# A change to a kernel

A Trainium2 kernel in raw Bass. Each change is traced through the code before it is run; then its result is given, and at the end why.

## The inputs

From the reference program:

~~~python
D_MODEL = 1024
BATCH = 1
SEQ = 128
DEPTH = 2
DEC_BATCH = 1
DEC_SEQ = 1024
PAST_LEN = 128
GRID_W = 64
N_MIXERS = 2
EXPAND = 2
D_INNER = EXPAND * D_MODEL
N_HEADS = 8
HEAD_DIM = D_INNER // (2 * N_HEADS)
V_DIM = 2 * HEAD_DIM
AXIS_DIM = HEAD_DIM // 2
ROPE_BASE = 10000.0
N_FOURIER_GROUPS = 8
FOURIER_GROUP_DIM = D_INNER // N_FOURIER_GROUPS
N_FOURIER_LAYERS = (DEPTH + 1) // 2
N_ATTN_LAYERS = DEPTH // 2
Q_BLOCK = 128
EPS = 1e-6
LAMBDA_STD = 0.1
kernel_name = 'hybrid_fnet_diffattn_dit_step'
_drawn_inputs = setup_inputs
def setup_inputs(seed: int = 0) -> dict:
    key = jax.random.key(seed)
    ks = jax.random.split(key, 19)
    nrm = jax.random.normal
    f32 = jnp.float32
    return {
        'x_prompt': nrm(ks[0], (BATCH, SEQ, D_MODEL), f32),
        'x_sample': nrm(ks[1], (DEC_BATCH, DEC_SEQ, D_MODEL), f32),
        'cache_k': nrm(ks[2], (DEC_BATCH, N_ATTN_LAYERS, PAST_LEN, N_HEADS, 2 * HEAD_DIM), f32),
        'cache_v': nrm(ks[3], (DEC_BATCH, N_ATTN_LAYERS, PAST_LEN, N_HEADS, V_DIM), f32),
        'c': nrm(ks[4], (DEC_BATCH, D_MODEL), f32),
        'c_ctx': nrm(ks[5], (D_MODEL,), f32),
        'norm_g': 1.0 + 0.01 * nrm(ks[6], (DEPTH, D_MODEL), f32),
        'w_ada': 0.5 * D_MODEL ** -0.5 * nrm(ks[7], (DEPTH, D_MODEL, 3 * D_MODEL), f32),
        'b_ada': 0.01 * nrm(ks[8], (DEPTH, 3 * D_MODEL), f32),
        'w_in_fourier': D_MODEL ** -0.5 * nrm(ks[9], (N_FOURIER_LAYERS, D_MODEL, 2 * D_INNER), f32),
        'w_out_fourier': D_INNER ** -0.5 * nrm(ks[10], (N_FOURIER_LAYERS, D_INNER, D_MODEL), f32),
        'w_in_attn': D_MODEL ** -0.5 * nrm(ks[11], (N_ATTN_LAYERS, D_MODEL, 4 * D_INNER), f32),
        'w_out_attn': D_INNER ** -0.5 * nrm(ks[12], (N_ATTN_LAYERS, D_INNER, D_MODEL), f32),
        'lam_q1': LAMBDA_STD * nrm(ks[13], (N_ATTN_LAYERS, HEAD_DIM), f32),
        'lam_k1': LAMBDA_STD * nrm(ks[14], (N_ATTN_LAYERS, HEAD_DIM), f32),
        'lam_q2': LAMBDA_STD * nrm(ks[15], (N_ATTN_LAYERS, HEAD_DIM), f32),
        'lam_k2': LAMBDA_STD * nrm(ks[16], (N_ATTN_LAYERS, HEAD_DIM), f32),
        'subln_g': 1.0 + 0.01 * nrm(ks[17], (N_ATTN_LAYERS, V_DIM), f32),
        'final_norm_g': 1.0 + 0.01 * nrm(ks[18], (D_MODEL,), f32),
    }
def setup_inputs(seed=0):
    import zlib
    import numpy as np
    out = dict(_drawn_inputs(seed))
    spreads = {}
    factors = {'cache_k': 7.531,
     'cache_v': 6.55,
     'norm_g': 5.907,
     'b_ada': 4.032,
     'lam_q1': 64.0,
     'lam_k1': 64.0,
     'lam_q2': 7.231,
     'lam_k2': 7.907,
     'subln_g': 63.831,
     'final_norm_g': 32.638}
    for name, (base, spread) in spreads.items():
        noise = np.random.default_rng([zlib.crc32(name.encode()), seed]).standard_normal(out[name].shape)
        drawn = base * np.exp(spread * noise) if base else spread * noise
        out[name] = __import__('jax').numpy.asarray(drawn.astype(out[name].dtype))
    for name, factor in factors.items():
        out[name] = (out[name] * factor).astype(out[name].dtype)
    return out
~~~

## The kernel

This version passes the check below. Parts that the changes do not touch are left out, as marked.

~~~python
import math
from contextlib import ExitStack
import numpy as np
import concourse.bass as bass
from concourse import mybir
F32 = mybir.dt.float32
F32R = mybir.dt.float32r
ALU = mybir.AluOpType
ACT = mybir.ActivationFunctionType
AX = mybir.AxisListType
P = 128
D = 1024
# ... lines 13 to 16 left out
CH = 384
NCH = T // CH
# ... lines 19 to 22 left out
UC = 256
PAST = 128
KEYS = NS + PAST
QT = NS // P
# ... lines 27 to 50 left out
class InverseRms:
    def __init__(self, sh, sem, ps, name, first, stop, sum_bank, banks):
        self.sh, self.ps, self.first, self.stop, self.sum_bank, self.banks = sh, ps, first, stop, sum_bank, banks
# ... lines 54 to 62 left out
    def turns(self, pe):
        pe.wait_ge(self.inverted, 1)
        for t in range(self.first, self.stop):
            bank, at = self.banks[(t - self.first) // NCH], t % NCH
            mm = pe.transpose(self.ps[:, bank, at * P:(at + 1) * P], self.sh.rms[:, t:t + 1].to_broadcast([P, P]), self.sh.ident[:, :])
# ... lines 68 to 74 left out
        for k, bank in enumerate(self.banks):
# ... lines 76 to 217 left out
        self.ps = ps
# ... lines 219 to 231 left out
def modulated_gate(nc, sh, fold, x_in, cond, w_ada, b_ada, norm_g, lam_in, subln, final_g, ident, w_src, g_d, w_u):
    with ExitStack() as ctx:
# ... lines 234 to 259 left out
        ps = fold.ps
# ... lines 261 to 320 left out
        def _(sp):
            sp.dma_start(cnd[:], cond).then_inc(cond_in, 16)
            sp.dma_start(wada0[:, 0, :], w_ada[0, 0][:, 0:2 * D]).then_inc(wada0_in[0], 16)
            for dst, src in ((lam4, lam_in), (sh.subln, subln), (sh.final_g, final_g), (sh.ident, ident),
# ... lines 325 to 359 left out
        def _(pe):
# ... lines 361 to 377 left out
            for j in range(2 * DT):
# ... lines 379 to 381 left out
                mm = pe.transpose(ps[:, TURNED, 4 * j:4 * j + 4], rows[:, j * P:(j + 1) * P], sh.ident[0:4, 0:4])
# ... lines 383 to 389 left out
            def spread(c):
# ... lines 391 to 394 left out
                for m in range(NCH):
                    t = NCH * c + m
                    mm = pe.transpose(ps[:, SPREAD[c], m * P:(m + 1) * P], sh.rms[:, t:t + 1].to_broadcast([P, P]), sh.ident[:, :])
                mm.then_inc(rms_spread, 1)
            def turn_sums(group):
# ... lines 400 to 403 left out
                for m in range(4):
                    j, c = (4 * group + m) // 2 % (2 * DT), m % 2
                    mm = pe.transpose(ps[:, sum_bank(group), m * P:(m + 1) * P], weighed[:, c, j * P:(j + 1) * P], sh.ident[:, :])
# ... lines 407 to 714 left out
def project(nc, sh, tiles, x_src, x_stored, rope, out, kept_d, past, ahead, heads):
# ... lines 716 to 734 left out
    with ExitStack() as ctx:
# ... lines 736 to 765 left out
        ps = ctx.enter_context(nc.psum_tensor("p1_ps", [P, 8, BANK], F32))
        Z1, Z2, Z3, Z4, LATE = 0, 1, 2, 4, (5, 6)
        WHOLE = ((Z1, Z2, LATE[0]), (Z3, Z4, LATE[1]))
        SCORE, TURN = 3, 7
# ... lines 770 to 773 left out
        STEPS = [(c, d) for c in range(NCH) for d in range(DT)]
# ... lines 775 to 799 left out
        own_scored, own_maxed, own_expd, own_inverted, own_weighed, own_combined, own_turned = (
            sem(f"own_{n}") for n in ("scored", "maxed", "expd", "inverted", "weighed", "combined", "turned"))
        own_hi, own_lo, own_multiplied, own_squared, own_logged, own_rooted, own_factor, own_scaled, own_back, own_gated = (
            sem(f"own_{n}") for n in ("hi", "lo", "multiplied", "squared", "logged", "rooted", "factor", "scaled",
                                      "back", "gated"))
# ... lines 805 to 814 left out
        def _(sp):
# ... lines 816 to 885 left out
            ahead(sp)
# ... lines 887 to 923 left out
        def _(pe):
# ... lines 925 to 938 left out
            def whole():
                pe.wait_ge(w_lo_done, w_ready(0, 1))
                for m, (c, d) in enumerate(STEPS[:2 * DT]):
# ... lines 942 to 1007 left out
            def own_attention(n, at, drained_ahead):
# ... lines 1009 to 1019 left out
                if at == 5:
# ... lines 1021 to 1023 left out
                    pe.transpose(ps[:, TURN, 0:P], own_e[:, 0, :], sh.ident[:, :]).then_inc(own_turned, 1)
                if at == 6:
                    pe.wait_ge(own_lo, n + 1)
                    pe.wait_ge(drained[s], drained_ahead + 1)
                    for j, (a, x) in enumerate(passes(own_at_hi[:, :], own_at_lo[:, :], v_hi[:, TT - 1, :], v_lo[:, TT - 1, :])):
                        mm = pe.matmul(ps[:, TURN, P:P + UC], a, x, start=(j == 0), stop=(j == 2), skip_group_check=True)
                    mm.then_inc(own_multiplied, 1)
                if at == 8:
                    pe.wait_ge(own_scaled, n + 1)
                    for h in range(2):
                        mm = pe.transpose(ps[:, SCORE, UC + h * P:UC + (h + 1) * P], own_o[:, h * P:(h + 1) * P], sh.ident[:, :])
# ... lines 1035 to 1042 left out
        def _(act):
# ... lines 1044 to 1077 left out
            for d in range(DT):
                act.wait_ge(t_done, 2 * DT + d + 1)
                for tok, which in PIECES:
                    op = act.activation(tiles.late_hi[:, d, tok], tiles.x_late[:, d, tok], ACT.Identity,
                                        bias=sh.mod[:, LAYER, d, which:which + 1])
# ... lines 1083 to 1139 left out
            def own_attention(n, at):
# ... lines 1141 to 1148 left out
                if at == 5:
                    act.wait_ge(own_turned, n + 1)
                    act.copy(own_at_hi[:, :], ps[:, TURN, 0:P]).then_inc(own_hi, 1)
                if at == 6:
                    act.wait_ge(own_multiplied, n + 1)
                    act.activation(own_junk[:, :], ps[:, TURN, P:P + UC], ACT.Square, scale=own_linv[:, 0:1],
# ... lines 1155 to 1159 left out
                if at == 7:
# ... lines 1161 to 1163 left out
                    act.activation(own_o[:, :], ps[:, TURN, P:P + UC], ACT.Identity, scale=own_ofac[:, 0:1]).then_inc(own_scaled, 1)
# ... lines 1165 to 1188 left out
        def _(dve):
            inverse_rms.invert(dve)
            dve.tensor_tensor(d_shift[:, :], sh.mod[:, LAYER, 4:8, 0], sh.mod[:, LAYER, 0:4, 0], ALU.subtract).then_inc(shift_done, 1)
            def norm(d):
# ... lines 1193 to 1195 left out
                for tok, which in PIECES:
                    x = tiles.x_late[:, d, tok]
                    op = dve.scalar_tensor_tensor(x, x, sh.mod[:, LAYER, DT + d, which:which + 1],
                                                  sh.ss[:, 2 * CH + tok.start:2 * CH + tok.stop], ALU.mult, ALU.mult)
                op.then_inc(t_done, 1)
            def low_half(d):
                dve.wait_ge(h_hi_done, 2 * DT + d + 1)
                for tok, which in PIECES:
                    op = dve.scalar_tensor_tensor(tiles.late_lo[:, d, tok], tiles.x_late[:, d, tok],
                                                  sh.mod[:, LAYER, d, which:which + 1],
# ... lines 1206 to 1324 left out
            def own_attention(n, at):
# ... lines 1326 to 1339 left out
                if at == 5:
                    dve.wait_ge(own_hi, n + 1)
                    dve.tensor_tensor(own_at_lo[:, :], ps[:, TURN, 0:P], own_at_hi[:, :].bitcast(F32),
# ... lines 1343 to 1367 left out
def fourier_mix(nc, sh, fold, w_u, w_ny, g_d, y_d, dft_tok, dft_chan, ahead):
    with ExitStack() as ctx:
# ... lines 1370 to 1423 left out
        ps = fold.ps
# ... lines 1425 to 1450 left out
        gated = sem("gated")
        g_in = [sem(f"g_in{s}") for s in range(3)]
        y_out = [nc.alloc_semaphore(f"f_y_out{s}") for s in range(2)]
        sh.heads_stored = [(semaphore, 16 * H // 2) for semaphore in y_out]
# ... lines 1455 to 1494 left out
        def _(sp):
# ... lines 1496 to 1519 left out
            for n in range(H):
# ... lines 1521 to 1524 left out
                if n == H - 2:
                    sp.wait_ge(tok_done, first_piece[H - 1] + 4)
                    ahead(sp)
                sp.wait_ge(gated, n + 1)
# ... lines 1529 to 1532 left out
        def _(pe):
# ... lines 1534 to 1566 left out
            def turn_ny():
                pe.wait_ge(ny_copied, 2)
                for t in range(TILE5):
                    mm = pe.transpose(ps[0:rows(t), NY + 2, H * t:H * t + H], ny_rows[:, token_tile(t)], sh.ident[0:H, 0:H])
# ... lines 1571 to 1591 left out
            def spectra(n):
# ... lines 1593 to 1595 left out
                if n >= 2:
                    pe.wait_ge(gated, n - 1)
# ... lines 1598 to 1699 left out
        def _(dve):
# ... lines 1701 to 1776 left out
            def gate(n):
                s = n % 2
                f, fc = ps[:, 3 + 2 * s:5 + 2 * s, :].rearrange("p a b -> p (a b)"), ps[:, 7, :]
                ya, yb, ga, gb = y[:, s, 0, :], y[:, s, 1, :], g[:, n % 3, 0, :], g[:, n % 3, 1, :]
                def pair(x, begin, step, take):
                    return x[:, begin:begin + 2 * step].rearrange("p (a b) -> p a b", b=step)[:, :, take]
                def turned(x, begin, step, take):
                    return x[:, begin:begin + 2 * step].rearrange("p (a b) -> p a b", b=step)[:, ::-1, take]
                dve.wait_ge(chan_done, n + 1)
                dve.wait_ge(g_in[n % 3], 16 * (n // 3) + 16)
                if n >= 2:
                    dve.wait_ge(y_out[s], 16 * (n // 2))
                step(dve.tensor_tensor(ya[:, 0:NS], f, ga[:, 0:NS], ALU.mult))
                step(dve.tensor_tensor(yb[:, 0:768:767], f[:, 0:768:767], gb[:, 0:768:767], ALU.mult))
                if n + 2 < H:
                    spectrum_lo(n + 2, 0)
                step(dve.tensor_tensor(pair(ya, NS, 64, slice(0, 64)), pair(fc, 2, 69, slice(0, 64)), pair(ga, NS, 64, slice(0, 64)), ALU.mult))
                step(dve.tensor_tensor(pair(yb, NS + 1, 63, slice(0, 63)), turned(fc, 3, 68, slice(0, 63)),
                                  pair(gb, NS + 1, 63, slice(0, 63)), ALU.mult))
                step(dve.tensor_tensor(yb[:, NS:T:127], fc[:, 2:135:132], gb[:, NS:T:127], ALU.mult))
                settle()
                dve.tensor_tensor(ya[0:1, NS + 64:T], fc[0:1, 3:67], ga[0:1, NS + 64:T], ALU.mult)
                dve.tensor_tensor(yb[0:1, NS + 64:T], fc[0:1, 71:135], gb[0:1, NS + 64:T], ALU.mult)
                dve.tensor_tensor(yb[0:1, NS:NS + 1], fc[0:1, 70:71], gb[0:1, NS:NS + 1], ALU.mult)
                dve.tensor_tensor(ya[0:1, 767:768], fc[0:1, 0:1], ga[0:1, 767:768], ALU.mult)
                dve.tensor_tensor(yb[0:1, 0:1], fc[0:1, 69:70], gb[0:1, 0:1], ALU.mult).then_inc(ctx_gated, 1)
                if n + 2 < H:
                    spectrum_lo(n + 2, 1)
                step(dve.tensor_tensor(pair(yb, 1, 511, slice(0, 255)), turned(f, 1, 511, slice(0, 255)),
                                  pair(gb, 1, 511, slice(0, 255)), ALU.mult))
                step(dve.tensor_tensor(pair(yb, 0, 512, slice(256, 512)), turned(f, 0, 512, slice(256, 512)),
                                  pair(gb, 0, 512, slice(256, 512)), ALU.mult))
                if n + 2 < H:
                    spectrum_lo(n + 2, 2)
                settle()
                dve.tensor_tensor(ya[0:1, 512:767], f[0:1, 1:256], ga[0:1, 512:767], ALU.mult)
                dve.tensor_tensor(ya[0:1, 768:NS], f[0:1, 256:512], ga[0:1, 768:NS], ALU.mult)
                dve.tensor_tensor(yb[0:1, 512:NS], f[0:1, 512:NS], gb[0:1, 512:NS], ALU.mult).then_inc(gated, 1)
                if n + 2 < H:
                    spectrum_lo(n + 2, 3)
# ... lines 1817 to 1821 left out
            for n in range(H):
                gate(n)
def out_project(nc, sh, layer, y_src, w_src, x_src, x_dst, tiles, stored, y_out=None, following=None):
    with ExitStack() as ctx:
# ... lines 1826 to 1839 left out
        ps = ctx.enter_context(nc.psum_tensor(f"o{layer}_ps", [P, 8, BANK], F32))
# ... lines 1841 to 1844 left out
        if y_out is not None:
# ... lines 1846 to 1856 left out
        if y_out is not None:
# ... lines 1858 to 1871 left out
        def _(sp):
# ... lines 1873 to 1908 left out
            if y_out is not None:
# ... lines 1910 to 1932 left out
        def _(pe):
# ... lines 1934 to 1970 left out
            if y_out is not None:
# ... lines 1972 to 1980 left out
        def _(act):
# ... lines 1982 to 2016 left out
            for d in range(DT):
# ... lines 2018 to 2022 left out
                if following is not None and d == 4:
                    for c in range(LAST):
                        next_hi(c)
                if following is not None and d == 6:
                    for b in range(2):
                        following.split_hi(act, 0, b)
            if y_out is not None:
                last_rms.root(act)
        @block.vector
        def _(dve):
# ... lines 2033 to 2062 left out
                    y_lo_half(1, e - LAG)
            for e in range(ET - LAG, ET - 1):
                y_lo_half(1, e)
            for c in range(LAST):
                for d in range(DT):
                    evict(c, d)
                    if d == 1:
                        y_lo_half(c + 1, ET - 1)
                for d in range(DT):
                    add(c, d)
                if c == 0:
                    for e in range(ET - 1):
                        y_lo_half(2, e)
            def next_norm(c):
                dve.wait_ge(early_rms.done, c + 1)
                dve.wait_ge(following.x_in[c], 16)
                for d in range(DT):
                    x_next = following.normed(c, d)
                    dve.scalar_tensor_tensor(x_next, x_next, sh.mod[:, layer + 1, DT + d, 0:1], sh.ss[:, chunk(c)],
                                             ALU.mult, ALU.mult).then_inc(following.t_done, 1)
            def next_lo(c):
                for d in range(DT):
                    dve.wait_ge(following.h_hi_done, DT * c + d + 1)
                    dve.scalar_tensor_tensor(following.half(1, c, d), following.normed(c, d),
                                             sh.mod[:, layer + 1, d, 0:1], following.half(0, c, d).bitcast(F32),
                                             ALU.add, ALU.subtract).then_inc(following.h_lo_done, 1)
            def mix(block):
                near, far = [block(k, 0) for k in range(2)], [block(k, 1) for k in range(2)]
                dve.wait_ge(following.h_lo_done, LAST * DT)
                dve.tensor_tensor(near[0], far[0], near[0], ALU.subtract).then_inc(following.t_summed, 1)
                dve.wait_ge(following.t_summed, 1)
                dve.tensor_tensor(far[0], far[1], far[0], ALU.subtract).then_inc(following.t_summed, 1)
                dve.wait_ge(following.t_summed, 2)
                dve.tensor_tensor(far[1], far[1], near[0], ALU.subtract).then_inc(following.t_summed, 1)
                dve.wait_ge(following.t_summed, 3)
                dve.tensor_tensor(near[1], near[1], far[1], ALU.subtract).then_inc(following.t_summed, 1)
            for d in range(DT):
                evict(LAST, d)
                add(LAST, d)
                if following is not None:
                    if d == 2:
                        for c in range(LAST):
                            next_norm(c)
                    if d == 4:
                        for c in range(LAST):
                            next_lo(c)
                    if d == 5:
                        mix(following.block)
                    if d == 6:
                        for b in range(2):
                            following.split_lo(dve, 0, b, b + 1)
                if d == 1:
                    early_rms.invert(dve)
                if y_out is not None and 3 <= d < DT - 1:
                    for k in range(4 * (d - 3), 4 * (d - 2)):
                        c, m = k // DT, k % DT
                        if m == 0:
                            dve.wait_ge(again_in[c], 16)
                            dve.wait_ge(early_rms.done, c + 1)
                        normalise(done_x[:, c, m, :], m, sh.ss[:, chunk(c)])
            if y_out is not None:
                last_rms.invert(dve)
                dve.wait_ge(last_rms.spread, 1)
                for d in range(DT):
                    normalise(x[d], d, ps[:, 1, 0:CH])
def attention(nc, sh, keys_in, g_d, y_d, ahead, following):
    with ExitStack() as ctx:
        def sb(name, shape, dt=F32):
            return ctx.enter_context(nc.sbuf_tensor(f"a_{name}", shape, dt))
        def sem(name):
            return sh.own(nc.alloc_semaphore(f"a_{name}"))
        q, k, v = keys_in.q, keys_in.k, keys_in.v
        def at(name, shape, offset, dt=F32):
            return nc.alloc_sbuf_tensor_at(f"a_{name}", shape, dt, offset=sh.base + offset)
        e = at("e", [P, 2, 2, KEYS], 69632)
        at_hi, at_lo = (at(n, [P, TT, P], 144384 + 4608 * k, F32R) for k, n in enumerate(("at_hi", "at_lo")))
        on = at("on", [P, 2, UC], 153600)
        junk = at("junk", [P, UC], 162816)
        g = at("g", [P, 2, 2, NS], 163840)
        sb("heads", [P, 162304 // 4])
# ... lines 2143 to 2149 stand in the diff
        g_in = [sem(f"g_in{s}") for s in range(2)]
        y_out = [nc.alloc_semaphore(f"a_y_out{s}") for s in range(2)]
        for semaphore, count in sh.values_stored:
            sh.own(semaphore)
        score = sem("score")
        maxed = sem("maxed")
        expd = sem("expd")
        inv_done = sem("inv_done")
        ratio_done = sem("ratio_done")
        combined = sem("combined")
        turned = sem("turned")
        at_hi_done = sem("at_hi_done")
        at_lo_done = sem("at_lo_done")
        av_done = sem("av_done")
        squared = sem("squared")
        logged = sem("logged")
        rooted = sem("rooted")
        factor = sem("factor")
        on_done = sem("on_done")
        o_turned = sem("o_turned")
        gated = sem("gated")
        STEPS = 2 * QT
        GROUPS = [(0, 1, 2, 3), (4, 5, 6, 7), (8,)]
        NG = len(GROUPS)
        def rotations(eng, rotate):
            for pair in range(H // 2):
                last = pair == H // 2 - 1
                for m in range(0 if pair == 0 else 2, STEPS + 2):
                    rotate(pair, m, last)
        def step(i, m, last):
            if m < 0 or (last and m >= STEPS):
                return None
            return i + m // STEPS, m % STEPS
        block = ctx.enter_context(nc.Block())
        @block.sync
        def _(sp):
            def load_g(n, s):
                sp.dma_start(g[:, s], g_d[n][:, :, 0:NS]).then_inc(g_in[s], 16)
            def store(n, s):
                sp.wait_ge(gated, QT * n + QT + 1)
                sp.dma_start(y_d[n][:, :, 0:NS], g[:, s]).then_inc(y_out[s], 16)
            for half in range(2):
                keys_in.load(sp, 1, 1, half)
            load_g(0, 0)
            keys_in.load_values(sp, 1, 1)
            load_g(1, 1)
            for semaphore, count in sh.values_stored:
                sp.wait_ge(semaphore, count)
            with sp.Fori(0, H // 2 - 1) as i:
                for s in range(2):
                    sp.wait_ge(av_done, QT * (2 * i + s + 1))
                    for half in range(2):
                        keys_in.load(sp, 2 * i + 2 + s, s, half)
                    keys_in.load_values(sp, 2 * i + 2 + s, s)
                    store(2 * i + s, s)
                    sp.wait_ge(y_out[s], 16 * i + 16)
                    load_g(2 * i + 2 + s, s)
            ahead(sp)
            for s in range(2):
                store(H - 2 + s, s)
# ... lines 2210 to 2219 stand in the diff
                if t == 0:
                    pe.wait_ge(qk_in[s][half], 96 * i + 96)
# ... lines 2222 to 2229 stand in the diff
                mm.then_inc(score, 1)
            def rotate(pair, m_, last):
                def turn(at_step, n):
                    if at_step is None:
                        return
                    i, m = at_step
                    if n == 0:
                        pe.wait_ge(combined, STEPS * i + m + 1)
                    pe.wait_ge(at_lo_done, NG * (STEPS * i + m) + n + 1)
                    for j, kt in enumerate(GROUPS[n]):
                        mm = pe.transpose(ps[:, TURN, j * P:(j + 1) * P], e[:, m % 2, 0, kt * P:(kt + 1) * P], sh.ident[:, :])
                    mm.then_inc(turned, 1)
                def apply(at_step, n):
                    if at_step is None:
                        return
                    i, m = at_step
                    s = m // QT
# ... lines 2247 to 2253 stand in the diff
                                                          v[s][0][:, kt, :], v[s][1][:, kt, :])):
                            mm = pe.matmul(ps[:, OB, 0:UC], a, x, start=(kt == 0 and j == 0),
                                           stop=(kt == TT - 1 and j == 2))
                    if n == NG - 1:
                        mm.then_inc(av_done, 1)
                def turn_o(at_step):
                    if at_step is None:
# ... lines 2261 to 2268 stand in the diff
                if last and m_ > STEPS:
# ... lines 2270 to 2278 stand in the diff
            scores((0, 0), 0)
            rotations(pe, rotate)
        @block.scalar
        def _(act):
            act.sem_inc(expd, 2)
            act.sem_inc(gated, 1)
            act.sem_inc(at_lo_done, 1)
            act.preload_act_table_set("natural_log_exp_and_others")
            def rotate(pair, m_, last):
                def exponential(at_step, half):
                    if at_step is None:
                        return
                    i, m = at_step
                    act.wait_ge(maxed, 2 * (STEPS * i + m) + half + 1)
                    act.activation(split3(e[:, m % 2, half, :]), ps[:, 3 * half:3 * half + 3, 0:CH], ACT.Exp, bias=nmax[:, m % 2, half:half + 1],
                                   scale=1.0, accum_out=lsum[:, m % 2, half:half + 1]).then_inc(expd, 1)
                def high_half(at_step, n):
                    if at_step is None:
                        return
                    i, m = at_step
                    tiles = GROUPS[n]
                    act.wait_ge(turned, NG * (STEPS * i + m) + n + 1)
                    act.copy(at_hi[:, tiles[0]:tiles[-1] + 1, :].rearrange("p a b -> p (a b)"),
                             ps[:, TURN, 0:len(tiles) * P]).then_inc(at_hi_done, 1)
                def mean_square(at_step):
                    if at_step is None:
                        return
                    i, m = at_step
                    s, n = m % 2, STEPS * i + m + 1
                    act.wait_ge(av_done, n)
                    act.activation(junk[:, :], ps[:, OB, 0:UC], ACT.Square, scale=linv[:, s, 0:1],
                                   accum_out=osum[:, s:s + 1]).then_inc(squared, 1)
                    act.wait_ge(squared, n)
                    act.activation(olog[:, s:s + 1], osum[:, s:s + 1], ACT.Ln, bias=sh.eps[:, 0:1],
                                   scale=1.0 / UC).then_inc(logged, 1)
                    act.wait_ge(logged, n)
                    act.activation(orstd[:, s:s + 1], olog[:, s:s + 1], ACT.Exp, scale=-0.5).then_inc(rooted, 1)
                def normalise(at_step):
                    if at_step is None:
                        return
                    i, m = at_step
                    act.wait_ge(factor, STEPS * i + m + 1)
                    act.activation(on[:, m % 2, :], ps[:, OB, 0:UC], ACT.Identity,
                                   scale=ofac[:, m % 2:m % 2 + 1]).then_inc(on_done, 1)
                now, ahead = step(pair, m_, last), step(pair, m_ + 1, last)
                back, back2 = step(pair, m_ - 1, False), step(pair, m_ - 2, False)
                if last and m_ > STEPS:
                    back = None
                ending = last and m_ == STEPS
                if ending:
                    following.ahead_w_hi(act, 0)
                    following.first_y_hi(act, 0)
                mean_square(back2)
                normalise(back2)
                high_half(back, 0)
                exponential(now, 1)
                if ending:
                    following.ahead_w_hi(act, 1)
                    following.first_y_hi(act, 1)
                high_half(back, 1)
                high_half(back, 2)
                exponential(ahead, 0)
            act.wait_ge(maxed, 1)
            act.activation(split3(e[:, 0, 0, :]), ps[:, 0:3, 0:CH], ACT.Exp, bias=nmax[:, 0, 0:1],
                           scale=1.0, accum_out=lsum[:, 0, 0:1]).then_inc(expd, 1)
            rotations(act, rotate)
        @block.vector
        def _(dve):
            def rotate(pair, m_, last):
                def maximum(at_step, half):
                    if at_step is None:
                        return
                    i, m = at_step
                    dve.wait_ge(score, 2 * (STEPS * i + m) + half + 1)
                    dve.tensor_reduce(nmax[:, m % 2, half:half + 1], ps[:, 3 * half:3 * half + 3, 0:CH], AX.XY, ALU.max, negate=True).then_inc(maxed, 1)
                def low_half(at_step, n):
                    if at_step is None:
                        return
                    i, m = at_step
                    tiles = GROUPS[n]
                    dve.wait_ge(at_hi_done, NG * (STEPS * i + m) + n + 1)
                    into = at_lo[:, tiles[0]:tiles[-1] + 1, :].rearrange("p a b -> p (a b)")
                    hi = at_hi[:, tiles[0]:tiles[-1] + 1, :].rearrange("p a b -> p (a b)").bitcast(F32)
                    dve.tensor_tensor(into, ps[:, TURN, 0:len(tiles) * P], hi, ALU.subtract).then_inc(at_lo_done, 1)
                def weigh(at_step):
                    if at_step is None:
                        return
                    i, m = at_step
                    s, n = m % 2, STEPS * i + m + 1
                    dve.wait_ge(expd, 2 * n + 2)
                    dve.reciprocal(linv[:, s, :], lsum[:, s, :]).then_inc(inv_done, 1)
                    dve.wait_ge(inv_done, n)
                    dve.tensor_scalar(ratio[:, s:s + 1], lsum[:, s, 0:1], linv[:, s, 1:2], sh.neg_lam[:, 0:1],
                                      ALU.mult, ALU.mult).then_inc(ratio_done, 1)
                def combine(at_step):
                    if at_step is None:
                        return
                    i, m = at_step
                    s, n = m % 2, STEPS * i + m + 1
                    dve.wait_ge(ratio_done, n)
                    dve.scalar_tensor_tensor(e[:, s, 0, 0:KEYS], e[:, s, 1, 0:KEYS], ratio[:, s:s + 1],
                                             e[:, s, 0, 0:KEYS], ALU.mult, ALU.add).then_inc(combined, 1)
                def scale_factor(at_step):
                    if at_step is None:
                        return
                    i, m = at_step
                    s, n = m % 2, STEPS * i + m + 1
                    dve.wait_ge(rooted, n)
                    dve.tensor_tensor(ofac[:, s:s + 1], orstd[:, s:s + 1], linv[:, s, 0:1], ALU.mult).then_inc(factor, 1)
                def gate(at_step):
                    if at_step is None:
                        return
                    i, m = at_step
                    s, t = m // QT, m % QT
                    dve.wait_ge(o_turned, STEPS * i + m + 1)
# ... lines 2394 to 2400 stand in the diff
                if last and m_ > STEPS:
                    back = None
# ... lines 2403 to 2409 stand in the diff
                weigh(now)
                low_half(back, 1)
                if ending:
                    following.first_y_lo(dve, 0)
                maximum(ahead, 0)
                low_half(back, 2)
                if ending:
# ... lines 2417 to 2422 stand in the diff
INPUTS = {
    "xT": (DT, P, T), "cond": (P, DT, 2), "w_ada": (2, DT, P, 3 * D), "b_ada": (P, 2, 3 * DT, 2),
    "norm_g": (P, 2, DT, 2), "lam": (P, 4), "subln": (P, 2), "final_g": (P, DT),
    "w_u": (2, DT, P, 2 * QUAD), "w_ny": (P, DT * H), "w_in0": (H, P, DT * UC), "w_out0": (ET, P, D), "w_in1": (4 * H, P, DT * UC), "w_out1": (ET, P, D),
    "cache_k": (P, H * 2 * PAST), "cache_v": (P, H * UC), "rope": (P, 2, T), "ident": (P, P),
    "dft_tok": (P, TOKC), "dft_chan": (P, CHANC),
}
OUTPUTS = {"yT": (DT, P, T), "new_k": (H, 2, 2, P // 2, NP), "new_v": (H, NP, UC)}
SCRATCH = {
    "g0": (ET, P, T), "y0": (ET, P, T), "x1": (DT, P, T),
    **{f"{what}_{part}": (H, 2, 2, P // 2, T) for what in "qk" for part in ("hi", "lo")},
    **{f"v_{part}": (H, P, TT, UC) for part in ("hi", "lo")},
    **{f"{what}_past_{part}": (P, H * UC) for what in "kv" for part in ("hi", "lo")},
    **{f"kept_{part}": (P, DT // 2, CH) for part in ("hi", "lo")},
    "g1": (ET, P, T), "y1": (ET, P, T),
    "x2": (DT, P, T),
}
def build(nc, a):
    with ExitStack() as ctx:
        sh = Shared()
        sh.semaphores, sh.cleared = [], []
        def sb(name, shape):
            return ctx.enter_context(nc.sbuf_tensor(name, shape, F32))
        sh.ones = sb("ones", [P, P])
        sh.cond = sb("cond_silu", [P, DT, 2])
        sh.bias = sb("ada_bias", [P, 2, 3 * DT, 2])
        sh.norm_g = sb("norm_g_cols", [P, 2, DT, 2])
        sh.ident = sb("ident", [P, P])
        sh.rms = sb("rms", [P, TT])
        sh.eps = sb("eps", [P, 1])
        sh.mod = sb("mod", [P, 2, 3 * DT, 2])
        sh.ss = sb("ss", [P, T])
        sh.neg_lam = sb("neg_lam", [P, 1])
        sh.subln = sb("subln_col", [P, 2])
        sh.final_g = sb("final_g_col", [P, DT])
        sh.base = (nc.sbuf_base + 31) // 32 * 32
        def tiles(x):
            return x.rearrange("(n b) p t -> n p b t", b=2)
        mixed_y = OutTiles(nc, sh, 0)
        with nc.psum_tensor("gf_ps", [P, 8, BANK], F32) as gate_fourier_ps:
            fold = FoldTiles(nc, sh, gate_fourier_ps)
            modulated_gate(nc, sh, fold, a["xT"], a["cond"], a["w_ada"], a["b_ada"], a["norm_g"], a["lam"], a["subln"], a["final_g"],
                           a["ident"], a["w_in0"], a["g0"], a["w_u"])
            sh.close_stage(nc)
            fourier_mix(nc, sh, fold, a["w_u"], a["w_ny"], tiles(a["g0"]), tiles(a["y0"]), a["dft_tok"], a["dft_chan"],
                        lambda eng: mixed_y.load(eng, a["y0"], a["w_out0"]))
        sh.close_stage(nc)
        projected = ProjectTiles(nc, sh, a["w_in1"])
        out_project(nc, sh, 0, a["y0"], a["w_out0"], a["xT"], a["x1"], mixed_y, sh.heads_stored, following=projected)
        sh.close_stage(nc)
        halves = "n c b r t -> n c (b r) t"
        by_part = lambda what, view, **sizes: [a[f"{what}_{part}"].rearrange(view, **sizes) for part in ("hi", "lo")]
        keys_in = HeadTiles(nc, sh, by_part("q", halves), by_part("k", halves),
                            by_part("k_past", "p (n c t) -> n c p t", n=H, c=2), by_part("v", "n p t v -> n p t v"),
                            by_part("v_past", "p (n v) -> n p v", n=H), tiles(a["g1"]), tiles(a["y1"]))
        def first_head(eng):
            for half in range(2):
                keys_in.load(eng, 0, 0, half)
        project(nc, sh, projected, a["x1"], mixed_y.x_out, a["rope"],
                {"new_k": a["new_k"], "new_v": a["new_v"], "g": a["g1"], "scale": sh.subln,
                 **{n: a[n] for what in "qkv" for n in (f"{what}_hi", f"{what}_lo")},
                 **{n: a[n] for what in "kv" for n in (f"{what}_past_hi", f"{what}_past_lo")}},
                [a[f"kept_{part}"] for part in ("hi", "lo")],
                past={"k": a["cache_k"], "v": a["cache_v"]}, ahead=first_head, heads=keys_in)
        sh.close_stage(nc)
        first_y = OutTiles(nc, sh, 1)
        attention(nc, sh, keys_in, tiles(a["g1"]), tiles(a["y1"]), lambda eng: first_y.load(eng, a["y1"], a["w_out1"]), first_y)
        sh.close_stage(nc)
        out_project(nc, sh, 1, a["y1"], a["w_out1"], a["x1"], a["x2"], first_y, sh.heads_stored, y_out=a["yT"])
        sh.close_stage(nc)
def frequencies():
    half = np.arange(NS // 4)
    sample = np.concatenate([2 * half, 2 * half + 1, -2 * (half + 1), -(2 * half + 1)]) % NS
    n = np.arange(NP // 2)
    prompt = np.concatenate([n, -(n + 1)]) % NP
    return sample, prompt
def stored_tokens():
    sample, prompt = frequencies()
    return np.concatenate([sample, NS + prompt])
def channel_pairs():
    c = np.arange(1, P)
    return np.append(c, 0), np.append(UC - c, P)
def tables():
# ... lines 2506 to 2541 left out
    return {"rope": rope.astype(f), "dft_tok": tokm.astype(f), "dft_chan": chan.astype(f), "ident": np.eye(P, dtype=f)}
def pair_order():
    half, axis, f = np.meshgrid(np.arange(2), np.arange(2), np.arange(32), indexing="ij")
# ... lines 2545 to 2551 left out
def layout(i):
    def units(w, order=None):
        w = w.reshape(DT, P, -1, UC)
        if order is not None:
# ... lines 2556 to 2561 left out
    both = lambda v: np.repeat(v[..., None], 2, axis=-1)
# ... lines 2563 to 2610 left out
~~~

## The check

Each version is built for the chip and then run in the instruction-level simulator with its race detector on. The run must end, and the outputs must be finite and agree with the reference within bounds. A version can fail by a data race, a semaphore race, a deadlock, NaN or inf, wrong values, a read of memory that it has not written, or a refusal by the build. The simulator fills memory that was never written with NaN and refuses most reads of bytes that still belong to an earlier tile.

## Change 1, to the kernel above

~~~diff
--- before.py
+++ after.py
@@ -2143,7 +2143,7 @@
         nmax, lsum, linv = (sb(n, [P, 2, 2]) for n in ("nmax", "lsum", "linv"))
         ratio, osum, olog, orstd, ofac = (sb(n, [P, 2]) for n in ("ratio", "osum", "olog", "orstd", "ofac"))
         ps = ctx.enter_context(nc.psum_tensor("a_ps", [P, 8, BANK], F32))
-        TURN, OB = 6, 7
+        TURN, OB, BACK = 6, 7, 3
         following.begin(nc, sh, 1)
         qk_in = [[sh.own(semaphore) for semaphore in pair] for pair in keys_in.arrived]
         v_in = [sh.own(semaphore) for semaphore in keys_in.v_arrived]
@@ -2210,10 +2210,8 @@
             sh.heads_stored = [(y_out[s], 16 * H // 2) for s in range(2)]
         @block.tensor
         def _(pe):
-            def scores(at_step, half, turn_between=None):
+            def scores(at_step, half):
                 if at_step is None:
-                    if turn_between is not None:
-                        turn_between()
                     return
                 i, m = at_step
                 s, t = m // QT, m % QT
@@ -2222,8 +2220,6 @@
                 pe.wait_ge(expd, 2 * (STEPS * i + m) + half + 1)
                 tok = slice(t * P, (t + 1) * P)
                 for j, (a, x) in enumerate(passes(*(x[:, half, tok] for x in q[s]), *(x[:, half, :] for x in k[s]))):
-                    if j == 2 and turn_between is not None:
-                        turn_between()
                     for c in range(NCH):
                         mm = pe.matmul(ps[:, 3 * half + c, 0:CH], a, x[:, c * CH:(c + 1) * CH],
                                        start=(j == 0), stop=(j == 2))
@@ -2247,7 +2243,8 @@
                     if n == 0:
                         if m % QT == 0:
                             pe.wait_ge(v_in[s], 64 * i + 64)
-                        pe.wait_ge(gated, STEPS * i + m + 1)
+                        if STEPS * i + m > 0:
+                            pe.wait_ge(on_done, STEPS * i + m)
                     pe.wait_ge(at_lo_done, NG * (STEPS * i + m) + n + 2)
                     for kt in GROUPS[n]:
                         for j, (a, x) in enumerate(passes(at_hi[:, kt, :], at_lo[:, kt, :],
@@ -2261,8 +2258,9 @@
                         return
                     i, m = at_step
                     pe.wait_ge(on_done, STEPS * i + m + 1)
+                    pe.wait_ge(gated, STEPS * i + m + 1)
                     for h in range(2):
-                        mm = pe.transpose(ps[:, OB, UC + h * P:UC + (h + 1) * P], on[:, m % 2, h * P:(h + 1) * P], sh.ident[:, :])
+                        mm = pe.transpose(ps[:, BACK + h, CH:CH + P], on[:, m % 2, h * P:(h + 1) * P], sh.ident[:, :])
                     mm.then_inc(o_turned, 1)
                 now, ahead = step(pair, m_, last), step(pair, m_ + 1, last)
                 back, back2 = step(pair, m_ - 1, False), step(pair, m_ - 2, False)
@@ -2270,9 +2268,10 @@
                     back = None
                 scores(now, 1)
                 turn(back, 0)
-                scores(ahead, 0, lambda: turn_o(back2))
+                scores(ahead, 0)
                 turn(back, 1)
                 apply(back, 0)
+                turn_o(back2)
                 turn(back, 2)
                 apply(back, 1)
                 apply(back, 2)
@@ -2394,7 +2393,7 @@
                     if t == 0:
                         dve.wait_ge(g_in[s], 16 * i + 16)
                     gt = g[:, s, :, t * P:(t + 1) * P]
-                    dve.tensor_tensor(gt, ps[:, OB, UC:2 * UC].rearrange("p (a b) -> p a b", a=2), gt,
+                    dve.tensor_tensor(gt, ps[:, BACK:BACK + 2, CH:CH + P], gt,
                                       ALU.mult).then_inc(gated, 1)
                 now, ahead = step(pair, m_, last), step(pair, m_ + 1, last)
                 back, back2 = step(pair, m_ - 1, False), step(pair, m_ - 2, False)
@@ -2403,7 +2402,6 @@
                 scale_factor(back2)
                 maximum(now, 1)
                 low_half(back, 0)
-                gate(back2)
                 ending = last and m_ == STEPS
                 if ending:
                     following.ahead_w_lo(dve, 0)
@@ -2417,6 +2415,7 @@
                     following.ahead_w_lo(dve, 1)
                     following.first_y_lo(dve, 1)
                 combine(now)
+                gate(back2)
             dve.wait_ge(score, 1)
             dve.tensor_reduce(nmax[:, 0, 0:1], ps[:, 0:3, 0:CH], AX.XY, ALU.max, negate=True).then_inc(maxed, 1)
             rotations(dve, rotate)
~~~

### Trace

1. The diff, hunk by hunk.
- `BACK = 3`: a new name for PSUM banks 3 and 4, which also hold the half-1 scores (banks 3, 4, 5, columns 0:384).
- `scores` loses `turn_between`: the `turn_o` transposes no longer sit before pass j == 2.
- `apply`, n == 0: the wait on `gated` becomes `on_done >= STEPS*i + m`, skipped at step 0.
- `turn_o`: gains `gated >= STEPS*i + m + 1`; writes `ps[:, BACK + h, 384:512]` in place of bank 7.
- PE order: `turn_o(back2)` moves behind `apply(back, 0)`.
- DVE `gate` reads `ps[:, 3:5, 384:512]`.
- DVE order: `gate(back2)` moves from behind `low_half(back, 0)` to behind `combine(now)`.

2. Shapes and legality. QT = 1024/128 = 8, STEPS = 16, H = 8, so N = 16i + m runs 0 to 63. A bank holds 512 fp32, so `CH:CH + P` = 384:512 ends at the bank's end. Each transpose writes [128, 128] fp32 within one bank. The `gate` input is [128, 2, 128], the shape of `gt`; it is the only PSUM tensor input. Both halves are written by `turn_o` for h = 0, 1 before `o_turned` is raised on the last transpose, and the Trainium skill, "TensorE: Matmul & The Clock Gate", states that matmuls complete in program order. The operands are legal and written before the read.

3. Rotation numbering. Rotation R has now = R, ahead = R+1, back = R−1, back2 = R−2. Pair 0 runs m_ = 0..17, later pairs m_ = 2..17, so R runs 0 to 65 without repeats. PE per rotation: scores(R,1), turn(R−1,0), scores(R+1,0), turn(R−1,1), apply(R−1,0), turn_o(R−2), turn(R−1,2), apply(R−1,1), apply(R−1,2). The printed counts do not depend on order, and every increment is kept, so the totals are as before.

4. Is bank 7 still protected without the `gated` wait? `apply(N, 0)` overwrites `ps[:, OB, 0:UC]`, last read by `mean_square(N−1)` and `normalise(N−1)`. `normalise(N−1)` raises `on_done` to N, and it follows `squared`, `logged`, `rooted`, `factor`. The new wait is `on_done >= N`: N = 1 needs 1, N = 40 needs 40, N = 63 needs 63. For N = 0 no earlier reader exists. `normalise(R−2)` is second on ACT in rotation R and needs `av_done` from rotation R−1 only. Bank 7 now holds only the open accumulation group, and `turn_o` no longer writes it. This closes.

5. Can the waits cycle? `turn_o(N)` in rotation N+2 waits `gated >= N+1`. With the preset `act.sem_inc(gated, 1)`, that is `gate(N−1)`, the last DVE instruction of rotation N+1, which needs `o_turned >= N` from PE in rotation N+1. `gate(R−2)` needs `turn_o(R−2)`, which follows `apply(R−1,0)`, needing `low_half(R−1,0)`, earlier on DVE. `low_half(R−1,2)` needs `turn(R−1,2)`, behind `turn_o(R−2)`, whose waits are on rotation R−1's gate and ACT's early `normalise`. For SP: `store(n)` waits `gated >= 8n+9`, which is `gate(8n+7)`; `gate(8n+16)` waits for the reload of g eight steps later. `scores(16,0)` in rotation 15 needs keys loaded after `av_done >= 8`; the s = 1 keys need `av_done >= 16` after `store(0)`, met at rotation 9. No cycle is found.

6. Values of the scores: a transpose into banks 3 and 4 clears the written-bits there. `scores(R,1)` finishes its three passes before `turn_o(R−2)` in PE order, and `scores(R+1,1)` begins with `start=(j == 0)`, which clears bits, not data, so columns 384:512 keep their content. The accumulation arithmetic is unharmed.

7. Is the PE write of `turn_o(R−2)` ordered against the readers of the half-1 scores in banks 3 and 4? The readers are DVE `maximum(R,1)` and ACT `exponential(R,1)`. `apply(R−1,0)` waits `at_lo_done >= 3(R−1)+2`, which with the preset of 1 is `low_half(R−1,0)`. That follows `maximum(R,1)` on DVE's FIFO queue. It does not cover `exponential(R,1)`, which comes after `high_half(R−1,0)` on ACT. `turn(R−1,1)` waits for the same count. `scores(R+1,0)` waits `expd >= 2(R+1)+1`; with the preset of 2 that is 2R+1 exponentials, ending at (R, half 0). `exponential(R,1)` is number 2R+2. For R = 2: the wait is 7, met by five exponentials, (0,0) to (2,0). `turn_o(0)` waits `on_done >= 1` and `gated >= 1`, neither behind `exponential(2,1)`. So ACT's read of `ps[:, 3:6, 0:384]` and PE's write of `ps[:, 3:5, 384:512]` have no order, from R = 2 up to R = 63.

8. Do disjoint columns excuse it? The Trainium skill, "PSUM — Partial Sum Buffer", states that two engines on the same bank and quadrant collide even at different addresses, and that guards must go by bank. Both accesses span all 128 partitions. In time, ACT starts `exponential(2,1)` right after `high_half(1,0)`, running about 1152 × 0.83 ns, while PE first runs nine score matmuls, four transposes and twelve apply matmuls. The exponential may often end first, but no semaphore says so.

9. Is the DVE read in `gate(R−2)` ordered against the next half-1 scores? `gate(R−2)` is now DVE's last instruction of rotation R and reads banks 3 and 4. `scores(R+1,1)` opens PE's rotation R+1, writes banks 3 to 5, and waits `expd >= 2(R+1)+2`, which is `exponential(R,1)`. The PE instruction before it, `apply(R−1,2)`, waits `at_lo_done >= 3(R−1)+4`, which is `low_half(R−1,2)`. DVE then runs `combine(R)` over 1152 columns and `gate(R−2)`. For R = 2: PE is released by `low_half(1,2)`, does three apply matmuls, then nine matmuls cycling over banks 3, 4, 5, while DVE runs `combine(2)` and `gate(0)`. No wait on `gated` stands ahead of `scores`; the next one is in `turn_o(R−1)`, later in rotation R+1. A PE write and a DVE read share banks 3 and 4 unordered, and both begin from the same event, so real overlap is likely.

10. Remaining neighbours. `gate(R−2)` against `exponential(R,1)`: `weigh(R)` waits `expd >= 2(R+1)+2` earlier on DVE, so that pair is ordered. `exponential(R+1,1)` waits for `maximum(R+1,1)`, behind `gate(R−2)` on DVE. The slot `on[:, m % 2]`: `normalise(N)` follows `av_done >= N+1`, raised by PE after `turn_o(N−2)`. Tail: rotation 64 has now and ahead empty, rotation 65 runs only `turn_o(63)` and `gate(63)`, bringing `gated` to 65 = 8·7+9 for the last store. These close.

11. Weighing. No deadlock, illegal operand or unwritten read was found, and the bytes touched by the unordered pairs are disjoint, so values survive unless a collision is counted. Two same-bank pairs lack any ordering on every schedule: `turn_o(0)` against `exponential(2,1)` first, then `gate(0)` against `scores(3,1)`, repeated in about sixty rotations. The check names a PSUM bank conflict as a data race. The forecast is a failure by data race on banks 3 and 4 near rotation 2; a pass would need the detector to go by bytes alone.

Verdict before the run: it fails with a data race (chance of passing: 14 in 100).

### Result

The version failed with a data race.

~~~text
PsumBankConflict: PSUM bank conflict (core 0): PE WRITE(a_ps) and the earlier Activation READ(a_ps) both use PSUM bank 3, partitions 0-31, and nothing orders them: the earlier instruction is Activation instruction #775 and engine PE is only synchronized with Activation instructions through #774.
Prior Instruction I-19877 : ACT Activation wait:S[a_maxed]>=6 out=[dt.float32@a_e_15312_set+1152:[[4608, 128], [1, 1152]], dt.float32@a_lsum_set+1:[[4, 128], [1, 1]]] in=[dt.float32@a_ps_set+1536:[[4096, 128], [512, 3], [1, 384]], dt.float32@a_nmax_set+1:[[4, 128], [1, 1]], 1, 0] func=ActivationFunctionType.Exp  update:S[a_expd]++1
Current Instruction I-15612 :  PE Matmult wait:S[a_gated]>=1 out=[dt.float32@a_ps_set+1920:[[4096, 128], [1, 128]]] in=[dt.float32@ident_set:[[128, 128], [1, 128]], dt.float32@a_on_15315_set:[[512, 128], [1, 128]]] start_tensor_calc=True stop_tensor_calc=True is_transpose=True tile_size=(128, 128) tile_position=(0, 0) 
~~~

## Trying a fix

Step 7 found this: the Activation read with `a_maxed` >= 6 is `exponential(2,1)`, and the PE write at offset 1920 with `a_gated` >= 1 is `turn_o(0)`, both in bank 3. `turn_o` needs an `expd` wait; half-1 `scores` needs a `gated` wait for step 9's pair.

~~~diff
--- before.py
+++ after.py
@@ -2219,4 +2219,6 @@
                     pe.wait_ge(qk_in[s][half], 96 * i + 96)
                 pe.wait_ge(expd, 2 * (STEPS * i + m) + half + 1)
+                if half == 1 and STEPS * i + m > 2:
+                    pe.wait_ge(gated, STEPS * i + m - 1)
                 tok = slice(t * P, (t + 1) * P)
                 for j, (a, x) in enumerate(passes(*(x[:, half, tok] for x in q[s]), *(x[:, half, :] for x in k[s]))):
@@ -2260,4 +2262,5 @@
                     pe.wait_ge(on_done, STEPS * i + m + 1)
                     pe.wait_ge(gated, STEPS * i + m + 1)
+                    pe.wait_ge(expd, min(2 * (STEPS * i + m) + 8, STEPS * H + 2))
                     for h in range(2):
                         mm = pe.transpose(ps[:, BACK + h, CH:CH + P], on[:, m % 2, h * P:(h + 1) * P], sh.ident[:, :])
~~~

`turn_o(N)` now follows `exponential(N+2,1)`, which raises `expd` to 2N+8; the cap 130 is the total with the preset. `scores(M,1)` follows `gate(M-3)`, which raises `gated` to M-1. Both events depend only on PE work issued before the waits, so no cycle is expected. The risks are a wrong count at rotations 64 and 65 and a pair in left-out tail code that the old `gated` wait ordered; both seem small. Chance of passing: 88 in 100.

The patched version passed the check.

The pass confirms that the counts close, that no deadlock follows and that no pair was hidden; it was not run on a chip. The patch cures the fault, though neither wait was tested alone. It gives up overlap: half-1 `scores` now wait behind `combine` and `gate`. Moving `gate(back2)` directly ahead of `combine(now)`, which was not tried, would take `combine` out of that wait but would not make the added `gated` wait needless, because `gate` would still follow `low_half(back, 2)`. In the forecast, "depend only on PE work" is too narrow: `gate` also waits for `g_in`. The tail risk was a guess at left-out lines.

## Why change 1 failed

The rule that decides comes from the Trainium skill, "PSUM — Partial Sum Buffer": two engines in one bank and quadrant need ordering even at disjoint columns. Before the change, the transposes stood in bank `OB`, which no exponential reads; `on_done` ordered them after `normalise`, and `apply`'s `gated` wait kept it behind `gate`. On a chip an overlap raises `PSUM_COLLISION` and can corrupt the read (not run).

The trace in hindsight. Step 7 decided it, with correct counts. The result settles the doubt of steps 8 and 11: for two engines in one PSUM bank and quadrant the detector goes by bank, not by bytes.

Four slips did not affect the outcome:
- Step 4, "needs `av_done` from rotation R−1 only": `normalise` also waits `factor`, which DVE raises in rotation R.
- Step 5, "eight steps later": from `gate(8n+7)` to `gate(8n+16)` is nine steps.
- Step 10, "rotation 65 runs only `turn_o(63)` and `gate(63)`": it also runs `mean_square`, `normalise` and `scale_factor` of step 63.
- Step 11, "The check names a PSUM bank conflict as a data race": the printed check names only a data race; the bank conflict shows in the message.

Step 9's second pair follows from the code, but no run showed it failing: the check stopped earlier, and the patched version orders both pairs at once. Step 2 took NS = 1024, H = 8 and a 512-column `BANK` from left-out lines; the message's 1152 and 512 confirm NS and `BANK`.

To carry over. When a PSUM output is moved into spare columns of a bank already in use, list every other engine's reads and writes of that bank in the same quadrants and find, with real counts, a semaphore chain that orders each against the new write and the new read. Disjoint columns within one bank and quadrant give no protection.
